# A change to a kernel

A Trainium2 kernel in raw Bass. Each change is traced through the code before it is run; then its result is given, and at the end why.

## The inputs

From the reference program:

~~~python
D_MODEL = 1024
BATCH = 1
SEQ = 512
DEPTH = 2
PLE_DIM = 256
HEAD_DIM = 64
SB_WIDTH = D_MODEL // 4
SB_HEADS = SB_WIDTH // HEAD_DIM
MLA_WIDTH = D_MODEL // 2
MLA_HEADS = MLA_WIDTH // HEAD_DIM
MLA_NOPE_DIM = 64
MLA_ROPE_DIM = 32
MLA_V_DIM = HEAD_DIM
MLA_Q_RANK = 384
MLA_KV_RANK = 256
CONV_WIDTH = D_MODEL // 4
CONV_K = 3
MIX_WIDTH = SB_WIDTH + MLA_WIDTH + CONV_WIDTH
IN_SIZES = (SB_WIDTH, SB_WIDTH, SB_WIDTH,
            MLA_Q_RANK, MLA_KV_RANK, MLA_ROPE_DIM,
            CONV_WIDTH, CONV_WIDTH, CONV_WIDTH)
IN_WIDTH = sum(IN_SIZES)
D_FF = 2816
Q_BLOCK = 128
ROPE_BASE = 10000.0
EPS = 1e-6
NEG_INF = -1e30
DEPTH_2 = 1
POOL_WINDOWS = (2, 4, 8, 16)
POOL_GROUPS = len(POOL_WINDOWS)
POOL_WIDTH = D_MODEL // 2
POOL_GROUP_DIM = POOL_WIDTH // POOL_GROUPS
RNN_WIDTH = D_MODEL
RNN_HEADS = 16
RNN_HEAD_DIM = RNN_WIDTH // RNN_HEADS
RNN_CONV = 4
LRU_C = 8.0
D_FF_2 = 3 * D_MODEL
FFN_CONV = 3
N_BRANCH = 2
RMS_EPS = 1e-6
IN_POOL = POOL_WIDTH
def setup_inputs(seed=0):
    out = dict(first_inputs(seed))
    for name, value in second_inputs(seed + 1).items():
        if name != "x":
            out[name + "_2"] = value
    return out
def setup_inputs(seed=0):
    import zlib
    import numpy as np
    out = dict(_drawn_inputs(seed))
    spreads = {}
    factors = {'g_mla_q': 7.43,
     'g_mla_kv': 4.621,
     'g_ffn2_post': 2.736,
     'g_ple_pre': 3.691,
     'g_mix_post_2': 2.882,
     'pool_scale_2': 3.359,
     'b_rg_gates_2': 50.554,
     'g_ffn_post_2': 3.14,
     'ffn_conv_b_2': 8.0,
     'g_ple_gate_2': 8.0,
     'g_ple_post_2': 6.029,
     'conv_b_2': 3.296}
    for name, (base, spread) in spreads.items():
        noise = np.random.default_rng([zlib.crc32(name.encode()), seed]).standard_normal(out[name].shape)
        drawn = base * np.exp(spread * noise) if base else spread * noise
        out[name] = __import__('jax').numpy.asarray(drawn.astype(out[name].dtype))
    for name, factor in factors.items():
        out[name] = (out[name] * factor).astype(out[name].dtype)
    return out
~~~

## The kernel

This version passes the check below. Parts that the changes do not touch are left out, as marked.

~~~python
from contextlib import ExitStack
import numpy as np
import concourse.bass as bass
from concourse import mybir
F32 = mybir.dt.float32
F32R = mybir.dt.float32r
BF16 = mybir.dt.bfloat16
I32 = mybir.dt.int32
ACT = mybir.ActivationFunctionType
ALU = mybir.AluOpType
AXX = mybir.AxisListType.X
P = 128
# ... lines 13 to 16 left out
LAYERS = 2
# ... lines 18 to 22 left out
NSPLIT = 4
# ... lines 24 to 27 left out
ROPE = 32
# ... lines 29 to 37 left out
HALF = T // 2
SEVEN = (0, 2, 4, 6, 9)
PHASES = 7
DOWN_SEVEN, DOWN_WHOLE = 8, 16
# ... lines 42 to 46 left out
ADDED = {"sum": (0, 1), "third": (1, 1)}
# ... lines 48 to 52 left out
    def done(self, *events):
        self.count += self.step
        for event in events:
            assert self.table.get(event, self.count) == self.count, event
            self.table[event] = self.count
        return self.handle, self.step
    def at(self, *event):
        return self.handle, self.table[event] if self.counted else 1
# ... lines 61 to 68 left out
def param_rows():
# ... lines 70 to 72 left out
    second = [[("g_mix_pre_2", 8), ("g_mix_post_2", 8), ("pool_scale_2", 4), ("conv_w_2", 32),
# ... lines 74 to 76 left out
    return layer, second
STAGES = ("ffn", "mix", "ffn", "ple") * LAYERS + ("mix2", "ffn", "ple")
LAST = len(STAGES) - 1
def layer_of(s):
# ... lines 81 to 91 stand in the diff
        for s, kind in enumerate(STAGES):
            if kind == "ffn":
# ... lines 94 to 101 left out
        self.place[key] = len(self.units)
        self.units.append(parts)
    def rows(self, name, layer, first, k, col, width):
# ... lines 105 to 109 left out
    def ffn(self, s):
        l = layer_of(s)
        gate, up, down, width, shift = (
            ("w_up_2", "w_up_2", "w_down_2", FF2, FF2) if s > 8 else
            ("w1_gate", "w1_up", "w1_down", FF, 0) if s % 4 == 0 else ("w2_gate", "w2_up", "w2_down", FF, 0))
        for g in range(width // 256):
            if g in seven_groups(s):
                for ph in range(PHASES):
                    self.add((s, "seven", g, ph))
                continue
# ... lines 120 to 129 stand in the diff
            self.add((s, "down", k), self.rows(down, l, k * P, 1, 0, D))
    def mix(self, s):
# ... lines 132 to 164 left out
    def first(self, s):
# ... lines 166 to 176 left out
        tile, before, last, ring = [], [], {}, 0
# ... lines 178 to 190 left out
    def loads(self):
        names = {u: key for key, u in self.place.items()}
        order, slot_of, held_by, ring, queue = [], {}, {}, [0, 1, SPARE], []
        def load(key, parts, slot, stage=None):
            order.append((key, parts, slot, held_by.get(slot), stage))
            slot_of[key], held_by[slot] = slot, key
        for u, parts in enumerate(self.units):
            name = names[u]
            s = name[0]
            if name[1] == "seven":
                if name[3]:
                    continue
                first = name[2] == seven_groups(s)[0]
# ... lines 204 to 224 left out
def build_program(nc, a, out):
    with ExitStack() as ctx:
# ... lines 227 to 234 left out
        def at(name, shape, dt, offset):
            return nc.alloc_sbuf_tensor_at(name, shape, dt, offset=int(offset))
# ... lines 237 to 249 left out
        R = sb("R", [P, T])
        RP = sb("RP", [P, T])
# ... lines 252 to 266 left out
        Q5C = sb("Q5C", [P, 2, HALF])
        VE = sb("VE", [P, T])
        C = at("C", [P, 2, 2, T], F32, g_at)
# ... lines 270 to 284 left out
        HIDL_LOW = hid_tile("HIDL_LOW", [P, 24, T], 0, F32R)
# ... lines 286 to 360 left out
        pe = sem("s_tensor")
        act = sem("s_scalar")
        vec = sem("s_vector")
        pool = sem("s_gpsimd")
        added = {q: sem(f"s_weights_added_{q}", 16) for q in ADDED}
# ... lines 366 to 379 left out
        W = Weights(a)
        tile_of, before_in_tile = W.tiles()
        loads, slot_of = W.loads()
        product_of = {W[s, "seven", g, ph]: (s, g, ph) for s in SEVEN for g in seven_groups(s) for ph in range(PHASES)}
# ... lines 384 to 413 left out
            return slice(h * HALF, (h + 1) * HALF)
# ... lines 415 to 421 stand in the diff
        def pair(tile, m, h):
            return tile[:, 2 * m:2 * m + 2, part(h)]
        def two(tile):
            return tile[:].rearrange("p (c t) -> p c t", c=2)
# ... lines 426 to 445 left out
        def slot_free(key):
# ... lines 447 to 451 left out
            return low.at(W[s, "seven", g, {"b11": 0, "third": 4, "b22": 5, "sum": 6}[q]])
        def third(bank):
            return ps[bank][:].rearrange("p (u c) -> p u c", u=2)
# ... lines 455 to 461 stand in the diff
                e.wait_ge(*pe.at("unit", W[3 if u in first_units[4] else 7, "proj", 1]))
            elif before_in_tile[u] is not None:
                e.wait_ge(*pe.at("unit", before_in_tile[u]))
        def split_high(e, u):
            n = W.size(u)
            if u not in product_of:
                e.wait_ge(*landed[raw_of(u)].at(u))
            else:
                s, g, ph = product_of[u]
                if ph in (1, 4):
                    e.wait_ge(*added[SPLIT_OF[ph]].at(s, g))
                elif ph in (2, 6):
                    e.wait_ge(*vec.at("weight_sum", s, g, ph))
                else:
                    e.wait_ge(*quarter_landed(s, g, SPLIT_OF[ph]))
            tiles_free(e, u)
            e.activation(WH[tile_of[u]][:, 0:n], raw[raw_of(u)][:, 0:n], ACT.Copy).then_inc(*high.done((u,)))
        def split_low(e, u):
            n = W.size(u)
            e.wait_ge(*high.at(u))
            e.tensor_tensor(WL[tile_of[u]][:, 0:n], raw[raw_of(u)][:, 0:n], WH[tile_of[u]][:, 0:n].bitcast(F32),
                            ALU.subtract).then_inc(*low.done((u,)))
# ... lines 484 to 543 left out
        def sync_fetch(e, s, i):
            e.wait_ge(*parked[i].at(s))
            e.wait_ge(*pe.at("seven", s, gated_groups(s) + 1, SUM_PRODUCTS[i]))
            e.dma_start(row_sums(HLF, i), sums[i].rearrange("p (k t) -> p k t", k=4)).then_inc(*fetched[i].done((s,)))
        def sync_sums(e, key):
# ... lines 549 to 563 stand in the diff
            if u == 4:
                e.dma_start(par[:], a["params"]).then_inc(*params_in.done(("params",)))
                e.dma_start(consts[:], a["constants"]).then_inc(*consts_in.done(("consts",)))
            if u == (0, 3, "b11"):
# ... lines 568 to 585 left out
            if u == W[8, "in", 2, 0]:
                e.wait_ge(*vec.at("x", 8, 0, 0))
                e.dma_start(pw[:], a["pool_w_2"][0].rearrange("g c d -> c g d")).then_inc(*small_in.done(("pool_w",)))
                e.wait_ge(*pe.at("unit", first_units[8][1]))
# ... lines 590 to 594 left out
            if u == W[LAST - 1, "down", DOWN_WHOLE]:
                e.wait_ge(*pe.at("unit", W[LAST - 1, "seven", seven_groups(LAST - 1)[-2], 6]))
# ... lines 597 to 659 left out
        def tensor_group(e, s, name, units, cols, banks, free, after={}, early=None):
            for kp, u in enumerate(units):
                wh, wl = high_of(u), low_of(u)
                e.wait_ge(*low.at(u))
                for i, bank in enumerate(banks):
                    for wait in free[i] if kp == 0 else ():
                        e.wait_ge(*wait)
# ... lines 667 to 708 left out
        def tensor_first_group(e, s, name, cols, free):
# ... lines 710 to 713 left out
            for h in range(2):
                for kp, u in enumerate(units):
# ... lines 716 to 718 left out
                    for i in range(4):
                        if kp == 0 and h == 0:
                            for wait in free[i]:
                                e.wait_ge(*wait)
# ... lines 723 to 744 left out
        def tensor_first_rows(e, units, operand, ready, free, banks=range(DC), opens=True):
            for k, u in enumerate(units[:-NSPLIT]):
                e.wait_ge(*low.at(u))
                for wait in ready(k):
                    e.wait_ge(*wait)
                for b in banks if k == 0 else range(DC):
                    for wait in free[b] if k == 0 else ():
                        e.wait_ge(*wait)
# ... lines 753 to 755 left out
                last.then_inc(*pe.done(("unit", u)))
        def tensor_rows(e, s, name, units, operand, ready, free):
            tensor_first_rows(e, units, operand, ready, free)
            nk = len(units)
            for pair in range(DC // 2):
                for k in range(nk - NSPLIT, nk):
                    u = units[k]
                    if pair == 0:
                        e.wait_ge(*low.at(u))
                        for wait in ready(k):
                            e.wait_ge(*wait)
                    for b in (2 * pair, 2 * pair + 1):
                        for wait in free[b] if k == 0 else ():
                            e.wait_ge(*wait)
# ... lines 770 to 775 left out
        def tensor_last_rows(e, s, units, operand, ready, free, banks=range(DC), opens=True):
# ... lines 777 to 779 left out
            for h in range(2):
                order = ([(k, b) for k in held for b in range(4)] + [(k, b) for b in range(4, DC) for k in held]
                         if h == 0 else [(k, b) for b in range(DC) for k in held])
                for k, b in order:
                    u = units[k]
                    if h == 0 and b == 0:
                        e.wait_ge(*low.at(u))
                        for wait in ready(k):
                            e.wait_ge(*wait)
# ... lines 789 to 801 left out
        def group_free(s, g):
            if g in seven_groups(s):
                return [[act.at("c21", s, g)], [act.at("c11", s, g)], [vec.at("c12", s, g)],
                        [vec.at("evacuated", s, g % 2, 3)]]
            return [[vec.at("evacuated", s, g, i)] for i in range(4)]
# ... lines 807 to 819 stand in the diff
        def tensor_seven(e, s, g):
# ... lines 821 to 828 stand in the diff
                return lambda kp: (HH[:, 2 * kp + j, part(t)], HL[:, 2 * kp + j, part(t)])
            def summed(i):
                if down:
# ... lines 832 to 835 left out
            products = ((x, True, chunk(0, 0), x_free),
# ... lines 837 to 840 left out
                        (z, False, summed(3), [act.at("q5", s, g), sum_ready(3)]),
                        (x, False, chunk(1, 1), [act.at("u3", s, g)]))
            for ph, (bank, opens, operand, waits) in enumerate(products):
                u = W[s, "seven", g, ph]
                e.wait_ge(*low.at(u))
# ... lines 846 to 857 stand in the diff
            def cols(i, j):
                first = (i % 2) * 512 + j * 256 + (i // 2) * P
                return slice(first, first + P)
# ... lines 861 to 863 left out
            tensor_group(e, s, "gate_up1", [W[s, "gu", 1, kp] for kp in range(4)], cols, group_banks(1), free,
                         early=lambda: tensor_x_squares(e, s))
# ... lines 866 to 883 stand in the diff
                    for wait in free[i] if kp == 0 else ():
                        e.wait_ge(*wait)
                    for j in range(2):
                        k, c = DOWN_SEVEN + 2 * kp + j, wide(i, j)
# ... lines 888 to 894 stand in the diff
        def token_low(s):
            return PTL2 if s == LAST else PTL
        def tensor_embeddings(e, s, c, first_bank, free):
# ... lines 898 to 900 left out
            for i in range(4):
                b = first_bank + i
                for wait in free[i]:
                    e.wait_ge(*wait)
# ... lines 905 to 908 left out
                last.then_inc(*pe.done(*[("embedding", s, 4 * c + i)] + ([("unit", u)] if i == 3 else [])))
# ... lines 910 to 973 left out
        def tensor_mix(e, s):
# ... lines 975 to 978 left out
            def keys_rope():
                e.wait_ge(*vec.at("rope_weights", s, DC - 1))
                e.wait_ge(*act.at("x_scale", s))
                for kc in range(DC):
                    rows = slice(kc % 4 * ROPE, kc % 4 * ROPE + ROPE)
# ... lines 984 to 1015 left out
        def tensor_attention(e, s):
            def q_rope(i):
# ... lines 1018 to 1025 left out
                last.then_inc(*pe.done(*[("q_rope", s, i)] + ([("unit", u)] if i else [])))
# ... lines 1027 to 1041 left out
            def key(n):
# ... lines 1043 to 1050 left out
                last.then_inc(*pe.done(*[("key", s, n)] + ([("unit", u)] if n == 3 else [])))
            def value(t):
# ... lines 1053 to 1063 left out
                last.then_inc(*pe.done(*[("value", s, t)] + ([("unit", u)] if t == 3 else [])))
# ... lines 1065 to 1204 left out
        def tensor_mix2(e, s):
# ... lines 1206 to 1230 left out
            in_group(1, range(4, DC), second_free(s - 1) + [[act.at("x_scale", s)]],
                     early=lambda: tensor_x_squares(e, s))
# ... lines 1233 to 1271 left out
        def scalar_x_sum_high(e, s):
            e.wait_ge(*vec.at("x_sum", s))
            e.activation(two(XSH), TZ[:, :, part(0)], ACT.Copy).then_inc(*act.done(("x_sum_high", s)))
# ... lines 1275 to 1302 left out
        def scalar_x_square(e, s, h, m):
# ... lines 1304 to 1308 left out
            e.activation(two(TOTAL_X[h] if m == 0 else SQX[m % 2]), pair(X, m, h), ACT.Square).then_inc(*act.done(
# ... lines 1310 to 1389 left out
        def scalar_first_high(e, u, c, *event):
            e.activation(WH[tile_of[u]][:, c], raw[raw_of(u)][:, c], ACT.Copy).then_inc(*high.done(event))
# ... lines 1392 to 1401 left out
        def scalar_tables(e):
            for name, table in (("sin", sinT), ("cos", cosT)):
                e.wait_ge(*vec.at(name))
# ... lines 1405 to 1411 stand in the diff
                e.wait_ge(*vec.at("x", s, 1, n // 2) if s else vec.at("h_low", 0, 1, n))
# ... lines 1413 to 1424 left out
        def scalar_copy(e, s, g, name, ph, bank, target, *waits):
            e.wait_ge(*pe.at("seven", s, g, ph))
            for wait in waits:
                e.wait_ge(*wait)
            e.activation(target, third(bank), ACT.Copy).then_inc(*act.done((name, s, g)))
        def scalar_silu(e, s, g, j):
            e.wait_ge(*vec.at("evacuated", s, g, 2 * j))
            e.activation(G[j][:], G[j][:], ACT.Silu).then_inc(*act.done(("gate", s, g, j)))
        def scalar_silu_half(e, s, g, t):
            e.wait_ge(*vec.at("gate_scaled", s, g, t))
            e.activation(C[:, 0, :, part(t)], C[:, 0, :, part(t)], ACT.Silu).then_inc(*act.done(("gate_half", s, g, t)))
# ... lines 1436 to 1438 left out
        def scalar_taps(e, s, g):
            for j in range(2):
                e.wait_ge(*vec.at("evacuated", s, g, 2 * j))
# ... lines 1442 to 1444 left out
        def scalar_taps_half(e, s, g, t):
            e.wait_ge(*vec.at("gate_scaled", s, g, t))
            e.wait_ge(*(vec.at("hidden", s, 3) if g == seven_groups(s)[0] else vec.at("hidden_half", s, g - 1, t)))
            for j in range(2):
                scalar_tap(e, s, g, j, part(t), C[:, 0, j, part(t)], "tap_half", s, g, t, j)
# ... lines 1450 to 1452 left out
        def scalar_gelu_half(e, s, g, t):
            e.wait_ge(*vec.at("gate_conv_half", s, g, t))
            e.activation(CG[:, :, part(t)], CG[:, :, part(t)], ACT.Gelu_apprx_tanh).then_inc(*act.done(
                ("gate_half", s, g, t)))
        def first_half_read(s, g):
            return vec.at("gate_conv_half", s, g, 1) if s > 8 else vec.at("hidden_half", s, g, 0)
        def scalar_hidden_high(e, s, k):
            e.wait_ge(*vec.at("hidden", s, k))
            if k < 16:
                e.wait_ge(*pe.at("seven", s, gated_groups(s) - 1, SUM_PRODUCTS[k % 8 // 2]))
            else:
                e.wait_ge(*low.at(W[s, "seven", seven_groups(s)[-1], 6]))
            e.activation(HIDH_HIGH[:, k, :], HIDF[:, k, :], ACT.Copy).then_inc(*act.done(("hidden_high", s, k)))
        def scalar_c21(e, s, g):
            scalar_copy(e, s, g, "c21", 6, seven_banks(s, g)[0], place(s, g, 1, 0))
        def scalar_row_sum_high(e, s, i):
            e.wait_ge(*vec.at("row_sum", s, i))
# ... lines 1470 to 1480 stand in the diff
            ahead = [W[s, "gu", 1, kp] for kp in range(4)]
            n = gated_groups(s)
# ... lines 1483 to 1507 left out
            for g in range(2, n):
                x, y, z = seven_banks(s, g)
                first = g == seven_groups(s)[0]
                if first:
                    rest = u2_free = u3_free = (vec.at("hidden", s, 3),)
                else:
                    u2_free = vec.at("hidden_half", s, g - 1, 0), first_half_read(s, g - 1)
                    u3_free = (vec.at("hidden_half", s, g - 1, 1),)
# ... lines 1516 to 1545 left out
                scalar_copy(e, s, g, "c11", 3, y, quadrant(0, 0), *rest)
                split_high(e, after_seven(s, g, 0))
# ... lines 1548 to 1562 stand in the diff
                split_high(e, W[s, "down", k])
                if s == 0 and k == DOWN_WHOLE + 4:
                    scalar_tables(e)
                if conv and k == 20:
                    scalar_tokens(e, LAST, PTOK2)
            scalar_end(e, s)
# ... lines 1569 to 1588 stand in the diff
            scalar_hidden_high(e, s, 2)
            split_high(e, W[s, "seven", n, 1])
# ... lines 1591 to 1593 left out
            split_high(e, W[s, "seven", n, 2])
            scalar_row_sum_high(e, s, 1)
# ... lines 1596 to 1601 stand in the diff
            if g == n:
                u2_free, u3_free = [vec.at("hidden_half", s, n - 1, 0), first_half_read(s, n - 1)], [
                    vec.at("hidden_half", s, n - 1, 1)]
# ... lines 1605 to 1614 stand in the diff
            split_high(e, W[s, "seven", g, 4])
            if g == n + 2:
                scalar_late_sum_high(e, s, 2)
            scalar_copy(e, s, g, "q5", 1, z, Q5C[:], vec.at("c22", s, g - 1))
# ... lines 1619 to 1621 left out
            scalar_copy(e, s, g, "u2", 2, x, place(s, g, 0, 1), *u2_free)
            split_high(e, W[s, "seven", g, 6])
            if g < n + 2:
                scalar_copy(e, s, g, "c11", 3, y, quadrant(0, 0), *c11_free)
# ... lines 1626 to 1641 stand in the diff
        def scalar_tokens(e, s, tokens):
            e.wait_ge(*tokens_in.at("tokens", s))
            if s == LAST:
                e.wait_ge(*pe.at("unit", W[s - 1, "seven", seven_groups(s - 1)[-1], 6]))
# ... lines 1646 to 2165 left out
        def vector_weight_sum(e, s, g, ph):
            if g not in seven_groups(s):
                return
            other = {2: "b22", 6: "b21"}[ph]
            e.wait_ge(*quarter_landed(s, g, other))
            target = raw_quarter(s, g, "sum")
            e.tensor_tensor(target[:], target[:], raw_quarter(s, g, other)[:], ALU.add).then_inc(*vec.done(
                ("weight_sum", s, g, ph)))
# ... lines 2174 to 2181 left out
        def vector_c22(e, s, g):
            e.wait_ge(*act.at("u3", s, g))
            e.tensor_tensor(place(s, g, 1, 1), Q5C[:], place(s, g, 1, 1), ALU.subtract).then_inc(*vec.done(
                ("c22", s, g)))
        def vector_c12(e, s, g):
            e.wait_ge(*act.at("u2", s, g))
            e.wait_ge(*pe.at("seven", s, g, 5))
            e.tensor_tensor(place(s, g, 0, 1), third(seven_banks(s, g)[2]), place(s, g, 0, 1), ALU.subtract).then_inc(
                *vec.done(("c12", s, g)))
        def vector_half_scale(e, s, g, t):
            if t:
                e.wait_ge(*act.at("c21", s, g))
                e.wait_ge(*vec.at("c22", s, g))
            else:
                e.wait_ge(*act.at("c11", s, g))
                e.wait_ge(*vec.at("c12", s, g))
            gates = C[:, 0, :, part(t)]
            e.tensor_tensor(gates, gates, R[:, part(t)].unsqueeze(1).to_broadcast([P, 2, HALF]), ALU.mult).then_inc(
                *vec.done(("gate_scaled", s, g, t)))
        def vector_half_hidden(e, s, g, t):
            e.wait_ge(*act.at("gate_half", s, g, t))
            gates = (CG if s > 8 else C[:, 0])[:, :, part(t)]
            e.tensor_tensor(HIDF[:, 2 * g:2 * g + 2, part(t)], gates, C[:, 1, :, part(t)], ALU.mult).then_inc(
                *vec.done(("hidden_half", s, g, t), *([("hidden", s, 2 * g), ("hidden", s, 2 * g + 1)] if t else [])))
        def vector_hidden_low(e, s, k):
            e.wait_ge(*act.at("hidden_high", s, k))
            if k < DOWN_WHOLE:
                e.wait_ge(*(vec.at("row_sum", s, 2 + k % 2) if k < DOWN_SEVEN else vec.at("late_sum", s, 3)))
            e.tensor_tensor(HIDL_LOW[:, k, :], HIDF[:, k, :], HIDH_HIGH[:, k, :].bitcast(F32), ALU.subtract).then_inc(
                *vec.done(("hidden_low", s, k)))
        def vector_row_sum(e, s, i):
            def rows(t, j):
                return HIDF[:, j:DOWN_SEVEN:2, part(t)]
            n = gated_groups(s)
            one, other, op = ((rows(1, 0), rows(1, 1), ALU.subtract),
                              (row_sums(HLF, 0), rows(0, 0), ALU.subtract),
                              (rows(0, 0), rows(1, 0), ALU.subtract),
                              (rows(0, 1), row_sums(HLF, 1), ALU.add))[i]
            if i == 0:
                e.wait_ge(*parked[2].at(s))
            else:
                if i != 2:
                    e.wait_ge(*vec.at("row_sum", s, i // 2))
                e.wait_ge(*pe.at("seven", s, n - 1, (0, 3, 6)[i - 1]))
            e.tensor_tensor(row_sums(HLF, i), one, other, op).then_inc(*vec.done(("row_sum", s, i)))
        def vector_late_sum(e, s, i):
            def rows(t, j):
# ... lines 2229 to 2232 left out
            if i == 0:
                e.wait_ge(*vec.at("hidden", s, DOWN_WHOLE - 1))
# ... lines 2235 to 2240 left out
        def vector_late_sum_low(e, s, i):
            e.wait_ge(*act.at("late_sum_high", s, i))
            e.tensor_tensor(row_sums(HL, i), row_sums(HLF, i), row_sums(HH, i).bitcast(F32), ALU.subtract).then_inc(
                *vec.done(("late_sum_low", s, i)))
        def vector_row_sum_low(e, s, i):
            e.wait_ge(*act.at("row_sum_high", s, i))
            e.tensor_tensor(row_sums(HL, i), row_sums(HLF, i), row_sums(HH, i).bitcast(F32), ALU.subtract).then_inc(
                *vec.done(("row_sum_low", s, i)))
# ... lines 2249 to 2256 left out
        def vector_conv_half(e, s, g, t):
            for k, sh in ((1, 1), (0, 2)):
                for j in range(2):
                    if k:
                        e.wait_ge(*act.at("tap_half", s, g, t, j))
                    else:
                        e.wait_ge(*vec.at("gate_tap_half", s, g, t, j))
                    columns = slice(HALF if t else sh, T if t else HALF)
                    before = slice(columns.start - sh, columns.stop - sh)
                    stt(e, CG[:, j, columns], C[:, 0, j, before], col2("ffn_conv_w_2", 24 * k + 2 * g + j),
                        CG[:, j, columns], ALU.mult, ALU.add).then_inc(*vec.done(
                            ("gate_tap_half", s, g, t, j) if k else ("gate_conv_half", s, g, t) if j else
                            ("gate_conv_first", s, g, t)))
        def vector_ffn(e, s):
# ... lines 2271 to 2298 left out
            for g in range(2, n):
                first = g == seven_groups(s)[0]
# ... lines 2301 to 2335 left out
                vector_weight_sum(e, s, g, 6)
                split_low(e, W[s, "seven", g, 6])
                split_low(e, after_seven(s, g, 0))
                if g in (8, 9):
                    vector_late_sum(e, s, 2 * (g - 8) + 1)
# ... lines 2341 to 2346 stand in the diff
                    vector_weight_sum(e, s, g + 1, 2)
# ... lines 2348 to 2355 stand in the diff
                if s == 0 and g in (3, 4):
                    vector_table(e, "sin", 2 * (g - 3))
                if s == 0 and g in (5, 6):
# ... lines 2359 to 2368 stand in the diff
                split_low(e, W[s, "down", k])
                if conv and k == 20:
                    vector_tokens(e, LAST, PTOK2)
            vector_end(e, s)
# ... lines 2373 to 2393 stand in the diff
            vector_hidden_low(e, s, 2)
            split_low(e, W[s, "seven", n, 1])
            vector_weight_sum(e, s, n, 2)
            vector_hidden_low(e, s, 4)
# ... lines 2398 to 2403 stand in the diff
            vector_hidden_low(e, s, 1)
            vector_hidden_low(e, s, 3)
            split_low(e, W[s, "seven", g, 4])
            vector_hidden_low(e, s, 5)
            vector_hidden_low(e, s, 7)
# ... lines 2409 to 2417 left out
            vector_c12(e, s, g)
            split_low(e, W[s, "seven", g + 1, 2])
        def vector_add(e, s, g, t, m):
            rows = quarter_out(s, g, t, m)
            if m:
# ... lines 2423 to 2432 stand in the diff
            vector_add(e, s, g - 1, 1, 1)
            split_low(e, W[s, "seven", g, 5])
            vector_weight_sum(e, s, g, 6)
            vector_add(e, s, g - 1, 1, 0)
# ... lines 2437 to 2439 left out
            vector_c22(e, s, g)
            vector_weight_sum(e, s, g + 1, 2)
# ... lines 2442 to 2447 stand in the diff
            if m:
                other = place(s, g, t, m)
                e.wait_ge(*vec.at("c22" if t else "c12", s, g))
                e.wait_ge(*vec.at("c22" if t else "c12", s, g - 1))
            else:
                other = third(x if t else y)
# ... lines 2454 to 2459 stand in the diff
            vector_late_sum_low(e, s, 2)
            split_low(e, W[s, "seven", g, 5])
            vector_late_sum_low(e, s, 3)
            vector_weight_sum(e, s, g, 6)
# ... lines 2464 to 2474 left out
        def vector_gate(e, s, n, columns, *event, bank=None):
            e.wait_ge(*pe.at("gate", *event))
            e.tensor_tensor(Y[:, n, columns], ps[n if bank is None else bank][:, columns], R[:, columns], ALU.mult).then_inc(*vec.done(
# ... lines 2478 to 2605 left out
        def vector_mix(e, s):
# ... lines 2607 to 2610 left out
            def take(no, b, o, *waits):
# ... lines 2612 to 3122 left out
def down_quarters(down):
    rows = down[:, :DOWN_WHOLE * P].reshape(len(down), 2, 4, 2, P, 2, 2, 2, P)
    return np.ascontiguousarray(rows.transpose(0, 1, 5, 3, 6, 4, 7, 2, 8)).reshape(len(down), 2, 2, 2, 2, P, UNIT)
def layout(inputs):
# ... lines 3127 to 3136 left out
    layer, second = param_rows()
    rows = [v[name][l].reshape(k, P) for l in range(LAYERS) for name, k in layer]
# ... lines 3139 to 3156 left out
~~~

## The check

Each version is built for the chip and then run in the instruction-level simulator with its race detector on. The run must end, and the outputs must be finite and agree with the reference within bounds. A version can fail by a data race, a semaphore race, a deadlock, NaN or inf, wrong values, a read of memory that it has not written, or a refusal by the build. The simulator fills memory that was never written with NaN and refuses most reads of bytes that still belong to an earlier tile.

## Change 1, to the kernel above

~~~diff
--- before.py
+++ after.py
@@ -81,11 +81,17 @@
     return s // 4 if s < 8 else 0
 def gated_groups(s):
     return (FF2 if s > 8 else FF) // 256
+def four_down(s):
+    return s < 9
+def early_units(s):
+    return 1 if four_down(s) else 4
 def seven_groups(s):
-    return range(2, gated_groups(s) + 3)
+    return range(2, gated_groups(s) + 3 + four_down(s))
+def down_groups(s):
+    return range(gated_groups(s), gated_groups(s) + 3 + four_down(s))
 def down_half(s, g):
     n = gated_groups(s)
-    return n % 2 if g == n else 1 - n % 2
+    return n % 2 if g in (n, n + 3) else 1 - n % 2
 class Weights:
     def __init__(self, a):
         self.a, self.units, self.place = a, [], {}
@@ -120,10 +126,10 @@
             for kp in range(4):
                 self.add((s, "gu", g, kp), self.rows(gate, l, kp * 256, 2, g * 256, 256),
                          self.rows(up, l, kp * 256, 2, g * 256 + shift, 256))
-        for kp in range(4):
+        for kp in range(early_units(s)):
             self.add((s, "early", kp),
                      self.rows(down, l, (DOWN_SEVEN + 2 * kp) * P, 2, down_half(s, gated_groups(s)) * 512, 512))
-        for g in seven_groups(s)[-3:]:
+        for g in down_groups(s):
             for ph in range(PHASES):
                 self.add((s, "seven", g, ph))
         for k in range(DOWN_WHOLE, width // P):
@@ -415,7 +421,10 @@
         def quadrant(t, j):
             return C[:, :, j, part(t)]
         def place(s, g, t, m):
-            return two((R, RP)[t]) if g == gated_groups(s) + 2 else quadrant(t, m)
+            n = gated_groups(s)
+            if g < n + 2:
+                return quadrant(t, m)
+            return two((R, RP)[t]) if m else C[:, t, 0, :].rearrange("p (c t) -> p c t", c=2)
         def quarter_out(s, g, t, m):
             half = 4 * down_half(s, g) + 2 * m
             return banks[:, half:half + 2, part(t)]
@@ -455,7 +464,8 @@
         def tiles_free(e, u):
             s = next((s for s in range(len(STAGES)) if u in held_units[s]), None)
             if s is not None and STAGES[s] == "ffn":
-                e.wait_ge(*pe.at("unit", W[s, "seven", seven_groups(s)[-1 - (tile_of[u] == NSPLIT + 1)], 6]))
+                g = gated_groups(s) + 1 if tile_of[u] == NSPLIT + 1 else seven_groups(s)[-1]
+                e.wait_ge(*pe.at("unit", W[s, "seven", g, 6]))
             elif s is not None and STAGES[s] == "mix":
                 e.wait_ge(*pe.at("unit", W[s, "out", 0]))
             elif u in first_units[4] + first_units[8] and tile_of[u] >= 2 * NSPLIT:
@@ -549,15 +559,17 @@
             for s in SEVEN:
                 n = gated_groups(s)
                 park_at = ((s, 10, "b11"), (s, 10, "b22"),
-                           *(((s, 11, "b11"), (s, 11, "b22")) if n > 11 else (W[s, "early", 0], W[s, "early", 2])))
+                           *(((s, 11, "b11"), (s, 11, "b22")) if n > 11 else (W[s, "early", 0], (s, 11, "sum"))))
                 if key in park_at:
                     sync_park(e, s, park_at.index(key))
                 if key == (s, n + 2, "b22"):
                     sync_fetch(e, s, 0)
                 if key == (s, n + 2, "b21"):
                     sync_fetch(e, s, 1)
-                if key == W[s, "down", DOWN_WHOLE]:
+                third, fourth = ((s, n + 3, "sum"), (s, n + 3, "b22")) if four_down(s) else (W[s, "down", DOWN_WHOLE],) * 2
+                if key == third:
                     sync_fetch(e, s, 2)
+                if key == fourth:
                     sync_fetch(e, s, 3)
         def sync_between(e, u):
             sync_sums(e, u)
@@ -807,13 +819,14 @@
         def seven_banks(s, g):
             n = gated_groups(s)
             b = group_banks(min(g, n - 1))
-            return (b[3], b[1], b[2]) if g == n + 1 else tuple(b[:3])
+            return (b[3], b[1], b[2]) if g in (n + 1, n + 3) else tuple(b[:3])
         def seven_free(s, g):
             n = gated_groups(s)
             if g <= n:
                 return group_free(s, g - 2 if g < n else n - 1)[:3]
-            first = [vec.at("evacuated", s, (n - 1) % 2, 3)] if g == n + 1 else [act.at("c21", s, n)]
-            return [first, [act.at("c11", s, g - 1)], [vec.at("c12", s, g - 1)]]
+            first = [vec.at("evacuated", s, (n - 1) % 2, 3)] if g == n + 1 else [act.at("c21", s, g - 2)]
+            second = [vec.at("half_added", s, 0, 0)] if g == n + 3 else [act.at("c11", s, g - 1)]
+            return [first, second, [vec.at("c12", s, g - 1)]]
         def row_sums(tile, i):
             j, t = SUM_QUADRANTS[i]
             return tile[:, j:DC:2, part(t)]
@@ -821,8 +834,9 @@
             x, y, z = seven_banks(s, g)
             x_free, _, z_free = seven_free(s, g)
             down = g >= gated_groups(s)
-            late = g == gated_groups(s) + 2
+            late = g > gated_groups(s) + 1
             base = DOWN_SEVEN if late else 0
+            first = 1 if g == gated_groups(s) + 3 else 0
             def chunk(j, t):
                 if down:
                     return lambda kp: (HIDH_HIGH[:, base + 2 * kp + j, part(t)], HIDL_LOW[:, base + 2 * kp + j, part(t)])
@@ -846,12 +860,12 @@
                 for wait in waits:
                     e.wait_ge(*wait)
                 for up in range(2):
-                    for kp in range(4):
+                    for kp in range(first, 4):
                         if down and ph in (0, 3) and up == 0:
                             e.wait_ge(*vec.at("hidden_low", s, base + 2 * kp + (ph == 3)))
                         c = slice(up * T + kp * P, up * T + (kp + 1) * P)
                         last = trio(e, ps[bank][:, part(up)], high_of(u)[:, c], low_of(u)[:, c], *operand(kp),
-                                    opens and up == kp == 0, kp == 3, not (opens and up == 0))
+                                    opens and up == 0 and kp == first, kp == 3, not (opens and up == 0))
                 last.then_inc(*pe.done(("seven", s, g, ph), ("unit", u)))
         def tensor_ffn(e, s):
             n_groups = gated_groups(s)
@@ -866,18 +880,19 @@
             for g in range(2, n_groups):
                 tensor_seven(e, s, g)
             tensor_early_rows(e, s)
-            for g in seven_groups(s)[-3:]:
+            for g in down_groups(s):
                 tensor_seven(e, s, g)
-            added = [[vec.at("quarter_added", s, t, m) for t in range(2)] for m in range(2)]
+            last = n_groups + 3 if four_down(s) else n_groups
+            added = [[vec.at("quarter_added", s, last, t, m) for t in range(2)] for m in range(2)]
             early, late = (list(range(4 * half, 4 * half + 4)) for half in (n_groups % 2, 1 - n_groups % 2))
             tensor_last_rows(e, s, [W[s, "down", k] for k in range(DOWN_WHOLE, 2 * n_groups)],
                              lambda k: (HIDH_HIGH[:, DOWN_WHOLE + k, :], HIDL_LOW[:, DOWN_WHOLE + k, :]),
                              lambda k: [vec.at("hidden_low", s, DOWN_WHOLE + k)],
                              [added[b % 4 // 2] if b in early else [act.at("seed", s, b % 4)] for b in range(DC)],
-                             early + late[2:] + late[:2], False)
+                             late + early if four_down(s) else early + late[2:] + late[:2], False)
         def tensor_early_rows(e, s):
             half, free = gated_groups(s) % 2, group_free(s, gated_groups(s) - 2)
-            for kp in range(4):
+            for kp in range(early_units(s)):
                 u = W[s, "early", kp]
                 e.wait_ge(*low.at(u))
                 for i in range(4):
@@ -888,7 +903,7 @@
                         if i == 0:
                             e.wait_ge(*vec.at("hidden_low", s, k))
                         last = trio(e, ps[4 * half + i][:], high_of(u)[:, c], low_of(u)[:, c], HIDH_HIGH[:, k, :],
-                                    HIDL_LOW[:, k, :], kp == j == 0, kp == 3 and j == 1)
+                                    HIDL_LOW[:, k, :], kp == j == 0, kp == early_units(s) - 1 and j == 1)
                 last.then_inc(*pe.done(("early", s, kp), ("unit", u)))
         def token_high(s):
             return PTH2 if s == LAST else PTH
@@ -1405,7 +1420,7 @@
                 e.activation(table[:], table[:], ACT.Sin).then_inc(*act.done((name,)))
         def after_seven(s, g, i):
             if g == gated_groups(s) - 1:
-                return W[s, "early", i]
+                return W[s, "early", i] if i < early_units(s) else W[s, "seven", g + 1, i - 1]
             return W[s, "seven", g + 1, i] if g < seven_groups(s)[-1] else W[s, "down", DOWN_WHOLE + i]
         def scalar_full(e, s, *chunks):
             for n in chunks:
@@ -1470,11 +1485,12 @@
             if i == 0:
                 e.wait_ge(*parked[3].at(s))
             e.activation(row_sums(HH, i), row_sums(HLF, i), ACT.Copy).then_inc(*act.done(("row_sum_high", s, i)))
-        def scalar_seed(e, s, i):
+        def scalar_seed(e, s, i, *waits):
             n = gated_groups(s)
             for t in range(2):
                 e.wait_ge(*vec.at("half_added", s, t, i // 2))
-            e.wait_ge(*act.at("c21", s, n + 1))
+            for wait in waits:
+                e.wait_ge(*wait)
             e.activation(ps[group_banks(n - 1)[i]][:], C[:, i % 2, i // 2, :], ACT.Copy).then_inc(*act.done(("seed", s, i)))
         def scalar_ffn(e, s):
             conv = s > 8
@@ -1548,15 +1564,19 @@
                 scalar_copy(e, s, g, "u3", 4, x, quadrant(1, 1), *u3_free)
                 split_high(e, after_seven(s, g, 1))
                 if g == n - 1:
-                    scalar_hidden_high(e, s, 10)
-                    scalar_hidden_high(e, s, 11)
+                    for k in (0, 2) if four_down(s) else (10, 11):
+                        scalar_hidden_high(e, s, k)
                 split_high(e, after_seven(s, g, 2))
                 if not conv:
                     scalar_silu_half(e, s, g, 0)
-            scalar_early_rows(e, s)
-            scalar_down_seven(e, s, n)
-            scalar_down_seven(e, s, n + 1)
-            scalar_down_seven(e, s, n + 2)
+            if four_down(s):
+                scalar_short_rows(e, s)
+            else:
+                scalar_early_rows(e, s)
+            for g in range(n, n + 3):
+                scalar_down_seven(e, s, g)
+            if four_down(s):
+                scalar_last_down_seven(e, s, n + 3)
             for k in range(DOWN_WHOLE + 2, 2 * n):
                 for row in range(2 * k - DOWN_WHOLE - 2, min(2 * k - DOWN_WHOLE, 2 * n)):
                     scalar_hidden_high(e, s, row)
@@ -1569,20 +1589,15 @@
         def scalar_early_rows(e, s):
             n = gated_groups(s)
             scalar_c21(e, s, n - 1)
-            if s > 8:
-                scalar_taps_half(e, s, n - 1, 0)
+            scalar_taps_half(e, s, n - 1, 0)
             split_high(e, W[s, "early", 3])
-            if s > 8:
-                scalar_gelu_half(e, s, n - 1, 0)
-                scalar_taps_half(e, s, n - 1, 1)
-            else:
-                scalar_silu_half(e, s, n - 1, 1)
+            scalar_gelu_half(e, s, n - 1, 0)
+            scalar_taps_half(e, s, n - 1, 1)
             scalar_hidden_high(e, s, 12)
             scalar_hidden_high(e, s, 13)
             scalar_row_sum_high(e, s, 0)
             split_high(e, W[s, "seven", n, 0])
-            if s > 8:
-                scalar_gelu_half(e, s, n - 1, 1)
+            scalar_gelu_half(e, s, n - 1, 1)
             scalar_hidden_high(e, s, 14)
             scalar_hidden_high(e, s, 15)
             scalar_hidden_high(e, s, 0)
@@ -1596,6 +1611,19 @@
             for k in range(1, DOWN_SEVEN, 2):
                 scalar_hidden_high(e, s, k)
             scalar_row_sum_high(e, s, 2)
+        def scalar_short_rows(e, s):
+            n = gated_groups(s)
+            scalar_c21(e, s, n - 1)
+            scalar_hidden_high(e, s, 4)
+            scalar_hidden_high(e, s, 6)
+            scalar_row_sum_high(e, s, 0)
+            split_high(e, W[s, "seven", n, 2])
+            scalar_row_sum_high(e, s, 1)
+            for k in range(1, DOWN_SEVEN, 2):
+                scalar_hidden_high(e, s, k)
+            scalar_silu_half(e, s, n - 1, 1)
+            scalar_row_sum_high(e, s, 2)
+            scalar_row_sum_high(e, s, 3)
         def scalar_down_seven(e, s, g):
             n = gated_groups(s)
             x, y, z = seven_banks(s, g)
@@ -1605,10 +1633,10 @@
                 c11_free = u2_free
             elif g == n + 1:
                 scalar_c21(e, s, n)
-                u2_free, u3_free, c11_free = ([vec.at("quarter_added", s, t, m)] for t, m in ((0, 1), (1, 1), (0, 0)))
+                u2_free, u3_free, c11_free = ([vec.at("quarter_added", s, n, t, m)] for t, m in ((0, 1), (1, 1), (0, 0)))
             else:
                 scalar_copy(e, s, n + 1, "c21", 6, seven_banks(s, n + 1)[0], quadrant(1, 0),
-                            vec.at("quarter_added", s, 1, 0))
+                            vec.at("quarter_added", s, n, 1, 0))
                 u2_free = u3_free = [vec.at("gate_scaled", s, n - 1, 1)]
             split_high(e, W[s, "seven", g, 3])
             scalar_copy(e, s, g, "p1", 0, x, third(y), seven_free(s, g)[1][0])
@@ -1626,16 +1654,42 @@
             split_high(e, after_seven(s, g, 0))
             scalar_copy(e, s, g, "u3", 4, x, place(s, g, 1, 1), *u3_free)
             split_high(e, after_seven(s, g, 1))
+            if four_down(s) and g == n:
+                scalar_hidden_high(e, s, 10)
+                scalar_hidden_high(e, s, 12)
             if g == n + 1:
                 scalar_late_sum_high(e, s, 0)
                 scalar_late_sum_high(e, s, 1)
-            if g < n + 2:
+                if four_down(s):
+                    for k in (14, 11, 13, 15):
+                        scalar_hidden_high(e, s, k)
+            if four_down(s) or g < n + 2:
                 split_high(e, after_seven(s, g, 2))
                 return
             scalar_hidden_high(e, s, DOWN_WHOLE)
             scalar_hidden_high(e, s, DOWN_WHOLE + 1)
             for i in (2, 3, 0, 1):
-                scalar_seed(e, s, i)
+                scalar_seed(e, s, i, act.at("c21", s, n + 1))
+        def scalar_last_down_seven(e, s, g):
+            x, y, z = seven_banks(s, g)
+            split_high(e, W[s, "seven", g, 3])
+            scalar_copy(e, s, g, "p1", 0, x, third(y), seven_free(s, g)[1][0])
+            split_high(e, W[s, "seven", g, 4])
+            scalar_seed(e, s, 0)
+            scalar_copy(e, s, g, "q5", 1, z, Q5C[:], vec.at("c22", s, g - 1))
+            split_high(e, W[s, "seven", g, 5])
+            scalar_copy(e, s, g, "u2", 2, x, place(s, g, 0, 1), vec.at("half_added", s, 0, 1))
+            split_high(e, W[s, "seven", g, 6])
+            scalar_copy(e, s, g, "c11", 3, y, place(s, g, 0, 0), act.at("seed", s, 0))
+            split_high(e, W[s, "down", DOWN_WHOLE])
+            scalar_seed(e, s, 1, act.at("c11", s, g))
+            scalar_copy(e, s, g, "u3", 4, x, place(s, g, 1, 1), vec.at("half_added", s, 1, 1))
+            split_high(e, W[s, "down", DOWN_WHOLE + 1])
+            scalar_hidden_high(e, s, DOWN_WHOLE)
+            scalar_hidden_high(e, s, DOWN_WHOLE + 1)
+            scalar_seed(e, s, 2, vec.at("c12", s, g))
+            scalar_copy(e, s, g, "c21", 6, x, place(s, g, 1, 0), act.at("seed", s, 1))
+            scalar_seed(e, s, 3, act.at("c21", s, g))
         def scalar_late_sum_high(e, s, i):
             e.wait_ge(*fetched[i].at(s))
             e.activation(row_sums(HH, i), row_sums(HLF, i), ACT.Copy).then_inc(*act.done(("late_sum_high", s, i)))
@@ -2341,6 +2395,8 @@
                 if g == n - 1:
                     vector_hidden_low(e, s, 8)
                     vector_hidden_low(e, s, 9)
+                    if four_down(s):
+                        vector_row_sum(e, s, 2)
                 split_low(e, after_seven(s, g, 1))
                 vector_c22(e, s, g)
                 if g < n - 1:
@@ -2348,8 +2404,8 @@
                 vector_c12(e, s, g)
                 vector_half_scale(e, s, g, 0)
                 if g == n - 1:
-                    vector_hidden_low(e, s, 10)
-                    vector_hidden_low(e, s, 11)
+                    for k in (0, 2) if four_down(s) else (10, 11):
+                        vector_hidden_low(e, s, k)
                 split_low(e, after_seven(s, g, 2))
                 if not conv:
                     vector_half_hidden(e, s, g, 0)
@@ -2359,10 +2415,17 @@
                     vector_table(e, "cos", 2 * (g - 5))
                 if g == n - 2:
                     vector_row_sum(e, s, 0)
-            vector_early_rows(e, s)
-            vector_first_down_seven(e, s, n)
-            vector_second_down_seven(e, s, n + 1)
-            vector_third_down_seven(e, s, n + 2)
+            if four_down(s):
+                vector_short_rows(e, s)
+                vector_first_of_four(e, s, n)
+                vector_second_down_seven(e, s, n + 1)
+                vector_third_of_four(e, s, n + 2)
+                vector_fourth_of_four(e, s, n + 3)
+            else:
+                vector_early_rows(e, s)
+                vector_first_down_seven(e, s, n)
+                vector_second_down_seven(e, s, n + 1)
+                vector_third_down_seven(e, s, n + 2)
             for k in range(DOWN_WHOLE + 2, 2 * n):
                 for row in range(2 * k - DOWN_WHOLE - 2, min(2 * k - DOWN_WHOLE, 2 * n)):
                     vector_hidden_low(e, s, row)
@@ -2373,21 +2436,16 @@
         def vector_early_rows(e, s):
             n = gated_groups(s)
             vector_half_scale(e, s, n - 1, 1)
-            if s > 8:
-                vector_conv_half(e, s, n - 1, 0)
+            vector_conv_half(e, s, n - 1, 0)
             split_low(e, W[s, "early", 3])
-            if s > 8:
-                vector_half_hidden(e, s, n - 1, 0)
-                vector_conv_half(e, s, n - 1, 1)
-            else:
-                vector_half_hidden(e, s, n - 1, 1)
+            vector_half_hidden(e, s, n - 1, 0)
+            vector_conv_half(e, s, n - 1, 1)
             vector_hidden_low(e, s, 12)
             vector_hidden_low(e, s, 13)
             vector_row_sum(e, s, 2)
             vector_row_sum(e, s, 3)
             split_low(e, W[s, "seven", n, 0])
-            if s > 8:
-                vector_half_hidden(e, s, n - 1, 1)
+            vector_half_hidden(e, s, n - 1, 1)
             vector_hidden_low(e, s, 14)
             vector_hidden_low(e, s, 15)
             vector_hidden_low(e, s, 0)
@@ -2398,6 +2456,33 @@
             vector_hidden_low(e, s, 6)
             vector_row_sum_low(e, s, 0)
             split_low(e, W[s, "seven", n, 2])
+        def vector_short_rows(e, s):
+            n = gated_groups(s)
+            vector_half_scale(e, s, n - 1, 1)
+            vector_weight_sum(e, s, n, 2)
+            vector_hidden_low(e, s, 4)
+            vector_hidden_low(e, s, 6)
+            split_low(e, W[s, "seven", n, 2])
+            vector_row_sum_low(e, s, 0)
+            vector_row_sum_low(e, s, 1)
+            vector_row_sum(e, s, 3)
+        def vector_first_of_four(e, s, g):
+            split_low(e, W[s, "seven", g, 3])
+            for k in range(1, DOWN_SEVEN, 2):
+                vector_hidden_low(e, s, k)
+            split_low(e, W[s, "seven", g, 4])
+            vector_half_hidden(e, s, g - 1, 1)
+            vector_row_sum_low(e, s, 2)
+            split_low(e, W[s, "seven", g, 5])
+            vector_row_sum_low(e, s, 3)
+            vector_weight_sum(e, s, g, 6)
+            split_low(e, W[s, "seven", g, 6])
+            split_low(e, W[s, "seven", g + 1, 0])
+            split_low(e, W[s, "seven", g + 1, 1])
+            vector_c22(e, s, g)
+            vector_weight_sum(e, s, g + 1, 2)
+            vector_c12(e, s, g)
+            split_low(e, W[s, "seven", g + 1, 2])
         def vector_first_down_seven(e, s, g):
             vector_row_sum_low(e, s, 1)
             split_low(e, W[s, "seven", g, 3])
@@ -2423,10 +2508,10 @@
                 e.wait_ge(*vec.at("c22" if t else "c12", s, g))
             else:
                 e.wait_ge(*act.at("c21" if t else "c11", s, g))
-            e.tensor_tensor(rows, rows, quadrant(t, m), ALU.add).then_inc(*vec.done(("quarter_added", s, t, m)))
+            e.tensor_tensor(rows, rows, place(s, g, t, m), ALU.add).then_inc(*vec.done(("quarter_added", s, g, t, m)))
         def vector_second_down_seven(e, s, g):
             split_low(e, W[s, "seven", g, 3])
-            e.wait_ge(*pe.at("early", s, 3))
+            e.wait_ge(*pe.at("early", s, early_units(s) - 1))
             vector_add(e, s, g - 1, 0, 1)
             vector_add(e, s, g - 1, 0, 0)
             split_low(e, W[s, "seven", g, 4])
@@ -2442,6 +2527,10 @@
             vector_late_sum_low(e, s, 0)
             vector_c12(e, s, g)
             vector_late_sum_low(e, s, 1)
+            if four_down(s):
+                vector_hidden_low(e, s, 10)
+                vector_hidden_low(e, s, 12)
+                vector_hidden_low(e, s, 14)
             split_low(e, W[s, "seven", g + 1, 2])
         def vector_half_add(e, s, g, t, m):
             x, y, _ = seven_banks(s, g)
@@ -2454,6 +2543,43 @@
                 e.wait_ge(*pe.at("seven", s, g, 6 if t else 3))
                 e.wait_ge(*act.at("c21" if t else "c11", s, g - 1))
             e.tensor_tensor(quadrant(t, m), other, quadrant(t, m), ALU.add).then_inc(*vec.done(("half_added", s, t, m)))
+        def vector_third_of_four(e, s, g):
+            split_low(e, W[s, "seven", g, 3])
+            vector_hidden_low(e, s, 11)
+            vector_hidden_low(e, s, 13)
+            vector_hidden_low(e, s, 15)
+            split_low(e, W[s, "seven", g, 4])
+            vector_late_sum_low(e, s, 2)
+            split_low(e, W[s, "seven", g, 5])
+            vector_late_sum_low(e, s, 3)
+            vector_weight_sum(e, s, g, 6)
+            split_low(e, W[s, "seven", g, 6])
+            split_low(e, W[s, "seven", g + 1, 0])
+            vector_half_add(e, s, g, 0, 0)
+            split_low(e, W[s, "seven", g + 1, 1])
+            vector_c22(e, s, g)
+            vector_half_add(e, s, g, 1, 1)
+            vector_weight_sum(e, s, g + 1, 2)
+            vector_c12(e, s, g)
+            vector_half_add(e, s, g, 0, 1)
+            split_low(e, W[s, "seven", g + 1, 2])
+        def vector_fourth_of_four(e, s, g):
+            vector_half_add(e, s, g - 1, 1, 0)
+            split_low(e, W[s, "seven", g, 3])
+            split_low(e, W[s, "seven", g, 4])
+            split_low(e, W[s, "seven", g, 5])
+            vector_weight_sum(e, s, g, 6)
+            split_low(e, W[s, "seven", g, 6])
+            split_low(e, W[s, "down", DOWN_WHOLE])
+            vector_add(e, s, g, 0, 0)
+            vector_c22(e, s, g)
+            vector_add(e, s, g, 1, 1)
+            split_low(e, W[s, "down", DOWN_WHOLE + 1])
+            vector_hidden_low(e, s, DOWN_WHOLE)
+            vector_hidden_low(e, s, DOWN_WHOLE + 1)
+            vector_c12(e, s, g)
+            vector_add(e, s, g, 0, 1)
+            vector_add(e, s, g, 1, 0)
         def vector_third_down_seven(e, s, g):
             split_low(e, W[s, "seven", g, 3])
             split_low(e, W[s, "seven", g, 4])
~~~

### Trace

1. Hunks in order.
- `four_down` (s<9), `early_units`, `seven_groups` and `down_groups` give four down groups 11..14 for n=11. Stage 9 (n=12) keeps three.
- Weights holds one early unit and seven units for each extra group.
- `place` sends m=1 of g>=n+2 to R/RP, and m=0 to `C[:, t, 0, :]`.
- `tiles_free` names group n+1 for tile NSPLIT+1.
- The sync park and fetch keys move.
- `seven_banks`, `seven_free`, `late` and `first` cover n+3.
- `tensor_ffn` changes bank order and waits. `tensor_early_rows` shrinks.
- `after_seven` and `scalar_seed` change. New scalar functions: `scalar_short_rows`, `scalar_last_down_seven`.
- `quarter_added` gains g. Four new vector functions appear.

2. Arithmetic coverage, n=11. `down_half` gives 1, 0, 0, 1 for groups 11..14. `base` is 0, 0, 8, 8. Half 1 gets rows 0..7 from group 11, rows 8,9 from early unit 0, and rows 10..15 from group 14 with `first`=1. Half 0 gets rows 0..15 from groups 12 and 13. Rows 16..21 come from the down units. Every product is summed once. Skipping kp=0 in all seven products of group 14 is a consistent restriction of the contraction. The start flag `opens and up == 0 and kp == first` still falls on the first matmul, so the bank's written-bits are cleared once and the second half overwrites.

3. Splits.
- `after_seven(10, 0/1/2)` yields early 0, (11,0), (11,1). Both short_rows do (11,2).
- Scalar group 11 does 3..6 then (12,0..2). Groups 12 and 13 do likewise through the `four_down(s) or g < n + 2` branch.
- The last function does (14,3..6), down 16, 17.
- Vector covers the same list in the same order, and the tail loop starts at k=18. No unit is missing or doubled.

4. Hidden rows.
- Scalar order: 8,9 in the loop (the call is left out), then 0,2, 4,6, 1,3,5,7, 10,12, 14,11,13,15, 16,17. The tail does rows 18..21 for k=18,19.
- Vector follows with 8,9, 0,2, 4,6, odd 1..7, 10,12,14, 11,13,15, 16,17.
- `tensor_seven` waits for even rows at ph 0 and odd rows at ph 3. For group 13, rows 10,12,14 are lowered in the second function and 11,13,15 in the third.

5. Does `vector_hidden_low(0)` destroy a row that a sum still reads? It waits for `row_sum` 2, and the added `vector_row_sum(e, s, 2)` precedes it. `row_sum` 1 also reads `rows(0, 0)`. Its call is left out and is absent from the short and early rows, so it lies in the loop; its exact place cannot be seen. Odd rows wait for `row_sum` 3, issued at the end of vector_short_rows, before vector_first_of_four.

6. Cycle check in short rows. Scalar's `row_sum_high(3)` waits for vector `row_sum` 3, which follows `row_sum_low(1)`. That needs scalar `row_sum_high(1)`, issued earlier. `silu_half(10,1)` needs `gate_scaled(10,1)`, vector's first act there. Group 11's u3 needs `hidden_half(10,1)`, which vector issues after low(11,4), and that needs only high(11,4). No loop forms.

7. Banks: group_banks(10) is the half opposite the early banks 4..7. Call it 0..3.
- Group 13 uses (0,1,2) and group 14 uses (3,1,2).
- Bank 3 waits for c21(12), copied at the start of scalar group 13.
- Bank 1 waits for `half_added` (0,0), the vector read of y for group 13.
- Bank 2 waits for c12(13). These are the last readers.

8. Seeds.
- Seed 0 writes bank 0 after both half_added(·,0), the second of which reads bank 0 following pe(13,6).
- Seed 1 writes bank 1 after c11(14).
- Seed 2 writes bank 2 after c12(14).
- Seed 3 writes bank 3 after c21(14), which waited for pe(14,6).
The same-bank rule of the Trainium skill's "PSUM — Partial Sum Buffer" is met, because every predecessor has a completion wait. The bits were set across each bank by earlier matmuls, so the non-opening last rows accumulate onto the seeds.

9. C overlap is the riskiest new storage. `place(14,0,0)` is `C[:,0,0,:]`, overlapping quadrants (0,0) and (1,0), which hold half sums. Their reader is seed 0, and c11 is copied with `act.at("seed", s, 0)`. `place(14,1,0)` is `C[:,1,0,:]`, read by seed 1, and c21 waits for it. Seeds 2 and 3 read j=1, untouched. The m=0 place for group 13 is never written: its c11 and c21 are taken from PSUM by half_add.

10. R and RP. Group 14's u2 overwrites R after `half_added` 0,1, and u3 overwrites RP after `half_added` 1,1; those adds were the last readers. Q5C waits for c22(13).

11. Second accumulation onto banks 4..7. `vector_add(14,t,m)` updates what `vector_add(11,t,m)` wrote on the same engine, where the Vector page asks for a completion wait. Scalar group 12 waits for the group 11 events (0,1), (1,1), (0,0), and the c21(12) copy waits for (1,0). Vector later waits on scalar events beyond these, so the order is carried. Tensor then waits for the group 14 events before touching the early half, and `late + early` matches when seeds and adds arrive.

12. Waits in the last group. Scalar's seed 0 needs vector half_add(13,1,0), the first line of vector_fourth_of_four, needing pe(13,6) and c21(12). c11 needs pe(14,3), whose low is next in vector. Seed 2 needs c12(14); vector reaches it after low(down 17) and hidden_low 17. Scalar issued both highs before seed 2. `hidden_high(16)` waits for low(14,6), issued by vector before any of that.

13. `tiles_free`: tile NSPLIT+1 keeps group n+1 while other held tiles move to group 14. This agrees with rows 0..7 having their last reader in group 12, though the alias is left out. The tile rotation itself is left out.

14. Sync. Park 3 moves to (11,"sum"), which is loaded before high(11,1), hence before `row_sum_high(0)`. Fetch 2 precedes load (14,"sum") and fetch 3 precedes (14,"b22"). If the raw slot of (14,"sum") were freed only by low(13,6), fetch 3 could never issue, since `late_sum_low(3)` precedes that low in vector. The slot assignment is left out; a slot freed by low(13,4) gives no cycle. The choice of quarter for group 14 in the load is left out too.

15. Stage 9: `seed` still gets c21(n+1), `added` uses g=n, and the dropped `s > 8` tests leave its branch. `place(s,14,t,1)` is still R/RP. Nothing changes there.

16. Weighing: no printed line gives a fault. The riskiest new access is c11(14) into C over the half sums, closed by `act.at("seed", s, 0)`. The remaining doubt is the unseen slot order behind fetch 3, which would be a deadlock. The forecast is a pass.

Verdict before the run: it passes the check (chance of passing: 72 in 100).

### Result

The version failed with a data race.

~~~text
RaceCondition: Single-core race (core 0)
READ(HLF_91) without proper synchronization with prior op WRITE(HL_51) which is DVE instruction #225, but this READ is only synchronized with DVE instructions through #220.
Prior Instruction I-8150 : DVE TensorTensor wait:S[s_scalar]>=120 out=[dt.float32r@HL_51_set:[[4096, 128], [1024, 4], [1, 256]]] in=[dt.float32@HLF_91_set:[[4096, 128], [1024, 4], [1, 256]], dt.float32@HH_50_set:[[4096, 128], [1024, 4], [1, 256]]] op=AluOpType.subtract  update:S[s_vector]++1
Current Instruction I-8153 : DVE TensorTensor wait:S[s_tensor]>=79 out=[dt.float32@HLF_91_set+768:[[4096, 128], [1024, 4], [1, 256]]] in=[dt.float32@HIDF_83_set+512:[[12288, 128], [1024, 4], [1, 256]], dt.float32@HLF_91_set:[[4096, 128], [1024, 4], [1, 256]]] op=AluOpType.add  update:S[s_vector]++1
~~~

## Trying a fix

The prior write is `vector_row_sum_low(e, s, 1)`, DVE #225, and the read is `vector_row_sum(e, s, 3)` after it in `vector_short_rows`. Its operands fit: output `HLF` at +768, `HIDF` at +512 and `row_sums(HLF, 1)` at offset 0. The read of `HLF_91` conflicts with a write to `HL_51` at the same offset, so the two are likely views of one memory, and the low part replaces the full sum. A wait alone would then add a remainder. The old `vector_early_rows` computed sum 3 before lowering sum 1; the new function reversed them. Sum 3 has to be formed first. Placing it before `vector_weight_sum(e, s, n, 2)`, by count #220, also lets `split_low` of (n, 2), through `split_high`'s wait, cover its read before sum 1 is overwritten.

~~~diff
--- before.py
+++ after.py
@@ -2460,4 +2460,5 @@
             n = gated_groups(s)
             vector_half_scale(e, s, n - 1, 1)
+            vector_row_sum(e, s, 3)
             vector_weight_sum(e, s, n, 2)
             vector_hidden_low(e, s, 4)
@@ -2466,5 +2467,4 @@
             vector_row_sum_low(e, s, 0)
             vector_row_sum_low(e, s, 1)
-            vector_row_sum(e, s, 3)
         def vector_first_of_four(e, s, g):
             split_low(e, W[s, "seven", g, 3])
~~~

Sum 3 now reads the full sum 1, and the later weight sum orders that read before the overwrite. Its wait for product 6 of group 10 adds no cycle: `vector_half_scale` already waits for `c21`, which waits for that product. Odd rows are still lowered later. What remains is a second fault behind the first, in the unseen raw slots, the fetches or the new fourth group. A pass is more likely than not. Chance of passing: 72 in 100.

The patched version passed the check.

The run confirms that forming sum 3 first removes the race and that the outputs agree; the patched version was not run on a chip. This is a cure. It costs a little order: `split_low` of (n, 2) and the hidden lows of rows 4 and 6 now queue behind sum 3. Directly before `vector_row_sum_low(e, s, 1)` would also be the right order of values, but no printed wait there orders the read by sum 3 before the overwrite. The allocations of `HL` and `HLF` are left out, but the message, which sets a write of `HL_51` against a read of `HLF_91`, shows that the two share bytes.

## Why change 1 failed

A full sum that is split in place must be read by every user before its low part is written. The message gives the race rule; the Trainium skill's Vector page adds that the DRAIN does not make a same-engine read-after-write safe. Before the change, `vector_early_rows` formed sum 3 first. A chip would be harmed (not run): the printed order asks for the wrong operand, and a missing wait adds possible stale reads.

The trace in hindsight. The forecast was wrong. Step 6 holds in what it states but stopped short: it noted that `row_sum` 3 "follows `row_sum_low(1)`", asked only whether that order could form a cycle, and never asked whether HL and HLF share bytes. Step 5 looked at the HIDF rows that the sums read, but not at the operand `row_sums(HLF, 1)`. Step 16 was wrong to say that no printed line gives a fault and to forecast a pass, and steps 9 and 16 put the greatest risk in C, where the run reported nothing.

Printed code pointed to the sharing. `sync_fetch` waits for `pe.at("seven", s, gated_groups(s) + 1, SUM_PRODUCTS[i])` before it writes `row_sums(HLF, i)`, and `vector_row_sum` waits for products of group n-1 before it writes sums 1 to 3 to HLF. The matmuls read HH and HL in the printed operands, so those waits make sense if HLF lies on HL.

The fetch deadlock that step 14 left open is not in the patched version, which leaves the sync code of the change alone and ran to the end.

To carry over. When a change moves a sum past the step that splits off a low part, check whether the low part is written over the full value, and list every later reader of that value. Waits on matmuls that stand before writes to a staging buffer are a sign of such sharing.
